# A change to a kernel

A Trainium2 kernel in Tile for eight cores. Each change is traced through the code before it is run; then its result is given, and at the end why.

## The inputs

From the reference program:

~~~python
D_MODEL = 1024
BATCH = 1
SEQ = 1024
DEPTH = 2
HEAD_DIM = 64
GROUP_WIDTH = D_MODEL // 4
MIX_WIDTH = 4 * GROUP_WIDTH
ML_HEADS = GROUP_WIDTH // HEAD_DIM
ML_CHUNK = 64
POOL_WINDOWS = (2, 4, 8, 16)
POOL_GROUPS = len(POOL_WINDOWS)
POOL_CH = GROUP_WIDTH // POOL_GROUPS
DIFF_HEADS = GROUP_WIDTH // HEAD_DIM
DIFF_QK_DIM = HEAD_DIM // 2
GQA_Q_HEADS = GROUP_WIDTH // HEAD_DIM
GQA_KV_HEADS = GQA_Q_HEADS // 2
GQA_GROUP = GQA_Q_HEADS // GQA_KV_HEADS
GRID_W = 64
ROPE_THETA = 10000.0
Q_BLOCK = 128
MEM_LEN = 256
CROSS_HEADS = 4
CROSS_HEAD_DIM = D_MODEL // CROSS_HEADS
D_FF = 256 * math.ceil(8 * D_MODEL / 3 / 256)
CONV_W = 3
EPS = 1e-6
IN_SIZES = (GROUP_WIDTH, GROUP_WIDTH, GROUP_WIDTH, GROUP_WIDTH, 4 * ML_HEADS,
            GROUP_WIDTH,
            DIFF_HEADS * 2 * DIFF_QK_DIM, DIFF_HEADS * 2 * DIFF_QK_DIM, DIFF_HEADS * HEAD_DIM,
            GQA_Q_HEADS * HEAD_DIM, GQA_KV_HEADS * HEAD_DIM, GQA_KV_HEADS * HEAD_DIM)
D_IN = sum(IN_SIZES)
~~~

The reference program's inputs, by name, type and shape, before any split over the cores:

~~~text
x: bfloat16 [1, 1024, 1024]
mem: bfloat16 [1, 256, 1024]
norm_mix: bfloat16 [2, 1024]
w_in: bfloat16 [2, 1024, 2576]
ml_bias_i: bfloat16 [2, 2, 4]
ml_bias_f: bfloat16 [2, 2, 4]
ml_norm: bfloat16 [2, 256]
pool_w: bfloat16 [2, 4, 64, 64]
pool_scale: bfloat16 [2, 256]
diff_qnorm: bfloat16 [2, 32]
diff_knorm: bfloat16 [2, 32]
diff_lambda: bfloat16 [2, 4, 32]
diff_subnorm: bfloat16 [2, 64]
gqa_qnorm: bfloat16 [2, 64]
gqa_knorm: bfloat16 [2, 64]
w_out: bfloat16 [2, 1024, 1024]
norm_cross: bfloat16 [2, 1024]
norm_mem: bfloat16 [2, 1024]
w_cq: bfloat16 [2, 1024, 1024]
w_ckv: bfloat16 [2, 1024, 2048]
cross_qnorm: bfloat16 [2, 256]
cross_knorm: bfloat16 [2, 256]
w_co: bfloat16 [2, 1024, 1024]
norm_ffn: bfloat16 [2, 1024]
w_ffn_in: bfloat16 [2, 1024, 5632]
ffn_conv: bfloat16 [2, 3, 2816]
ffn_conv_b: bfloat16 [2, 2816]
w_ffn_out: bfloat16 [2, 2816, 1024]
~~~

## The kernel

This version passes the check below. Parts that the changes do not touch are left out, as marked.

~~~python
import contextlib
import math
import numpy as np
import ml_dtypes
import concourse.bass as bass
from concourse import mybir
AF = mybir.ActivationFunctionType
OP = mybir.AluOpType
AX = mybir.AxisListType
BF = mybir.dt.bfloat16
F32 = mybir.dt.float32
HF = mybir.dt.float16
GROUPS = [list(range(8))]
ALL = ("core_a", "core_b", "hbm")
D = 1024
EPS = 1e-6
NEG = -1.0e30
WINS = (2, 4, 8, 16)
FF = 2816
NF = 22
NR = 3
RING = ["r0", "r1", "r2", "kv2", "w_o0", "w_o1", "w_b", "w_c", "w_d", "w_e", "r0", "r1", "r2", "kv2", "w_o0", "w_o1", "w_b"]
def input_shard_spec():
    return {
        "x": (None, ALL, None),
        "cross_knorm": (None, "hbm"),
    }
def _tables():
    pos = np.arange(1024, dtype=np.float32)
    inv = (np.float32(10000.0) ** (-np.arange(0, 32, 2, dtype=np.float32) / np.float32(32))).astype(np.float32)
    row = np.floor(pos / 64).astype(np.float32)
    col = pos - row * 64
    def cs(p):
        ang = p[:, None] * inv[None, :]
        c, s = np.cos(ang), np.sin(ang)
        return np.concatenate([c, c], 1), np.concatenate([-s, s], 1)
# ... lines 37 to 40 left out
    T = np.zeros((8, 9, 8, 8), np.float32)
    V = np.full((8, 9, 8), NEG, np.float32)
    H = np.zeros((8, 16, 8), np.float32)
    P = np.zeros((8, 8), np.float32)
# ... lines 45 to 63 left out
    A = np.zeros((8, 128, 4, 128), np.float32)
    E = np.zeros((128, 4, 16), np.float32)
# ... lines 66 to 80 left out
    I = np.eye(128, dtype=np.float32)
# ... lines 82 to 87 left out
def kernel(tc, ins, outs):
# ... lines 89 to 92 left out
    NPER = 576 + 72 + 128 + 8
    with tc.tile_pool(name="cst", bufs=1) as cst, \
            tc.tile_pool(name="wts", bufs=1) as wts, \
            tc.tile_pool(name="act", bufs=1) as act, \
            tc.tile_pool(name="wk", bufs=1) as wk, \
            contextlib.ExitStack() as stack:
        banks = {}
        def psum_phase(mid_bufs):
            stack.pop_all().close()
            banks["p"] = stack.enter_context(tc.tile_pool(name="ps", bufs=1, space=bass.MemoryType.PSUM))
            banks["mid"], banks["big"], banks["acc"] = mid_bufs, (8 - mid_bufs) // 2, 8 - mid_bufs
        def PS(shape, dt, name, tag):
            return banks["p"].tile(shape, dt, name=name, tag=tag, bufs=banks[tag])
        def P_(tag):
            return PS([128, 1024] if tag == "big" else [128, 512], F32, "p_" + tag, tag)
        def PT():
            return PS([128, 1024], HF, "p_tp", "mid")
# ... lines 110 to 112 left out
        x = act.tile([128, D], F32, name="x")
        xb0 = wk.tile([128, D], BF, name="xb", tag="hrow", bufs=2)
        dma(out=xb0[:], in_=ins["x"][0])
        nc.vector.tensor_copy(x[:], xb0[:])
        idh = cst.tile([128, 128], HF, name="idh")
        dma(out=idh[:], in_=t_ih[:, :])
        gmix = cst.tile([128, D], BF, name="gmix")
        dma(out=gmix[:], in_=ins["norm_mix"][0:1, :].to_broadcast([128, D]))
        def both(dst, src):
            dma(out=dst, in_=src.unsqueeze(0).to_broadcast([128] + list(src.shape)))
        def win_load(l, between=None):
            w = ins["w_in"][l].rearrange("(a p) n -> p a n", p=128)
            tl = {n: wts.tile([128, 8, c], BF, name="w_" + n) for n, c in (("a", 272), ("b", 512), ("c", 512), ("d", 512), ("e", 512), ("f", 256))}
            A = tl["a"]
            nc.sync.dma_start(out=A[:, :, 0:256], in_=w[:, :, 2320:2576])
            nc.sync.dma_start(out=A[:, :, 256:272], in_=w[:, :, 1024:1040])
            B = tl["b"]
# ... lines 130 to 135 left out
            C = tl["c"]
            nc.sync.dma_start(out=C[:], in_=w[:, :, 256:768])
            F = tl["f"]
            nc.sync.dma_start(out=F[:], in_=w[:, :, 1040:1296])
            E = tl["e"]
# ... lines 141 to 143 left out
        gb = cst.tile([128, 2, 192], BF, name="gb")
        smb = cst.tile([128, 2, 16], BF, name="smb")
        rope = wk.tile([128, 384], F32, name="rope", tag="cv0", bufs=2)
        cfm = cst.tile([128, 512], F32, name="cfm")
# ... lines 148 to 152 left out
        def gate_loads():
            both(smb[:, :, 0:8], ins["ml_bias_i"].rearrange("a d h -> a (d h)"))
            both(smb[:, :, 8:16], ins["ml_bias_f"].rearrange("a d h -> a (d h)"))
            dma(out=cfm[:, 0:256], in_=t_cf[:, 0:256])
        W0 = win_load(0, gate_loads)
        dma(out=cfm[:, 256:512], in_=t_cf[:, 256:512])
        Aown = cst.tile([128, 4, 128], HF, name="Aown")
        Aedge = cst.tile([128, 4, 16], HF, name="Aedge")
        dma(out=Aedge[:], in_=t_E[:, :].rearrange("p (g t) -> p g t", g=4))
        dma(out=Aown[:], in_=t_A[bass.ds(pid, 1), :, :].rearrange("a p (g t) -> (a p) g t", g=4))
        per = cst.tile([128, NPER], F32, name="per")
# ... lines 164 to 166 left out
        Hm = per[:, 648:776].rearrange("p (j r) -> p j r", j=16)
        Pm = per[:, 776:784]
        mb = [wk.tile([128, D], BF, name="memraw", tag="e", bufs=4) for _ in range(2)]
# ... lines 170 to 172 left out
        for l in range(2):
            wkv.append(wts.tile([128, 8, 256], BF, name="wkv", tag=("r0", "r1")[l]))
# ... lines 175 to 177 left out
        stg = cst.tile([128, 128], BF, name="stg")
        nc.vector.memset(stg[:], 0.0)
        idb = cst.tile([128, 128], BF, name="idb")
# ... lines 181 to 192 left out
        mln = cst.tile([128, 2, 256], BF, name="mln")
        psc = cst.tile([128, 2, 256], BF, name="psc")
        dsn = cst.tile([128, 2, 64], BF, name="dsn")
        dlm = cst.tile([128, 2, 128], BF, name="dlm")
        pw = cst.tile([128, 2, 2, 64], BF, name="pw")
# ... lines 198 to 203 left out
        stc = [cst.tile([88, 128], BF, name="stc", tag="stc", bufs=2) for _ in range(2)]
# ... lines 205 to 208 left out
        epst = cst.tile([128, 1], F32, name="epst")
        nc.vector.memset(epst[:], EPS)
        epsl = cst.tile([128, 2], F32, name="epsl")
        for l in range(2):
            nc.vector.memset(epsl[:, l:l + 1], EPS / (1.0 - LAM0[l]) ** 2)
        zer8 = cst.tile([8, 128], F32, name="zer8")
        nc.vector.memset(zer8[:], 0.0)
        one8 = cst.tile([8, 128], F32, name="one8")
        nc.vector.memset(one8[:], 1.0)
        cols = cst.tile([128, 128], F32, name="cols")
        ccol = cst.tile([128, 2, 88], F32, name="ccol")
        def late_cols():
            pt = PS([128, 1024], BF, "p_st", "mid")
            nc.tensor.transpose(pt[:, 0:128], stg[:], idb[:])
            nc.vector.tensor_copy(cols[:], pt[:, 0:128])
        def late_ccol():
            for l in range(2):
                pt = PS([128, 1024], BF, "p_st", "mid")
                nc.tensor.transpose(pt[:, 0:88], stc[l][:], idb[0:88, 0:88])
                nc.vector.tensor_copy(ccol[:, l, :], pt[:, 0:88])
        def col(nm, k):
            return cols[:, rows[nm] + k:rows[nm] + k + 1]
        def warm(n):
            t = P_("mid")
            for _ in range(n):
                m_ = nc.tensor.matmul(t[:], idh[:], Aown[:].rearrange("p g t -> p (g t)"), start=True, stop=True)
                tc.keep_in_program_order(m_)
        def rsqrt(dst, src, scale, eps=None):
            n = dst.shape[0]
            nc.scalar.activation(dst, src, AF.Ln, bias=epst[0:n, :] if eps is None else eps, scale=scale)
            nc.scalar.activation(dst, dst, AF.Exp, scale=-0.5)
        def bcl(ap, shape):
            return ap.to_broadcast(shape)
        def norm_rs(srcs):
            junk = wk.tile([128, D], HF, name="junk", tag="yT", bufs=2)
            s2 = wk.tile([128, 2], F32, name="s2")
            b2 = wk.tile([128, 1], F32, name="b2")
            rs = wk.tile([128, 1], F32, name="rs")
            for n in range(2):
                nc.scalar.activation(junk[:, n * 512:(n + 1) * 512], srcs[n], AF.Square, accum_out=s2[:, n:n + 1])
            nc.vector.tensor_scalar(b2[:], s2[:, 0:1], 1.0 / D, EPS, OP.mult, OP.add)
            nc.scalar.activation(rs[:], s2[:, 1:2], AF.Ln, bias=b2[:], scale=1.0 / D)
            nc.scalar.activation(rs[:], rs[:], AF.Exp, scale=-0.5)
            return rs
        def layer_norm_T(gain_row, dst, pos, last=False):
# ... lines 254 to 256 left out
            h = wk.tile([128, D], HF, name="h", tag="hrow", bufs=2)
# ... lines 258 to 269 left out
        GC = cst.tile([128, 2, 192], F32, name="GC")
        GS = cst.tile([128, 2, 192], F32, name="GS")
        def rope_gains(l):
            nc.vector.tensor_tensor(out=GC[:, l, :], in0=gb[:, l, :], in1=rope[:, 0:192], op=OP.mult)
            gv = gb[:, l, :].rearrange("p (a b c) -> p a b c", a=6, b=2)
            sv = rope[:, 192:384].rearrange("p (a b c) -> p a b c", a=6, b=2)
            ov = GS[:, l, :].rearrange("p (a b c) -> p a b c", a=6, b=2)
            for b in range(2):
                nc.vector.tensor_tensor(out=ov[:, :, b, :], in0=gv[:, :, 1 - b, :], in1=sv[:, :, b, :], op=OP.mult)
            for t in (GC, GS):
                nc.vector.tensor_scalar(t[:, l, 0:32], t[:, l, 0:32], 32.0 ** -0.5, None, OP.mult)
                nc.vector.tensor_scalar(t[:, l, 64:128], t[:, l, 64:128], 0.125, None, OP.mult)
        rope_gains(0)
        maskb = cst.tile([128, 2, 128], BF, name="maskb")
        nc.gpsimd.tensor_copy(maskb[:], maskneg)
        lam = cst.tile([128, 2], F32, name="lam")
        def late_lam():
            lt = wk.tile([128, 4, 32], F32, name="lt", tag="xn", bufs=2)
            dv = dlm[:].rearrange("p l (a b d) -> p (l a) b d", a=2, b=2)
            nc.vector.tensor_tensor(out=lt[:], in0=dv[:, :, 0, :], in1=dv[:, :, 1, :], op=OP.mult)
            ls = wk.tile([128, 4], F32, name="ls")
            nc.vector.tensor_reduce(out=ls[:], in_=lt[:], axis=AX.X, op=OP.add)
            nc.scalar.activation(ls[:], ls[:], AF.Exp)
            lsv = ls[:].rearrange("p (l a) -> p l a", a=2)
            nc.vector.tensor_tensor(out=lam[:], in0=lsv[:, :, 0], in1=lsv[:, :, 1], op=OP.subtract)
            for l in range(2):
                nc.vector.tensor_scalar(lam[:, l:l + 1], lam[:, l:l + 1], LAM0[l], None, OP.add)
        biasf = cst.tile([128, 2, 16], F32, name="biasf")
        nc.vector.tensor_copy(biasf[:], smb[:])
        ksl = act.tile([128, 8, 64], HF, name="ksl")
        qsl = act.tile([128, 4, 256], HF, name="qsl")
        gksl = act.tile([128, 2, 128], HF, name="gksl")
        gqsl = act.tile([128, 4, 2, 128], HF, name="gqsl")
# ... lines 303 to 305 left out
        pay1 = act.tile([128, 256], HF, name="pay1")
        pay1v = act.tile([128, 130], HF, name="pay1v")
        pay2 = act.tile([128, 512], HF, name="pay2")
        pay2v = act.tile([128, 260], HF, name="pay2v")
        pay3f = act.tile([128, 162], F32, name="pay3")
# ... lines 311 to 313 left out
        vml = act.tile([128, 4, 65], HF, name="vml")
        nc.gpsimd.memset(vml[:, :, 64:65], 1.0)
        glF = act.tile([128, 2, 8], F32, name="glF")
        glB = act.tile([128, 2, 8], F32, name="glB")
        nc.gpsimd.memset(glF[:], 0.0)
        nc.gpsimd.memset(glB[:], 0.0)
        aext = act.tile([128, 9, 8], F32, name="aext")
        nc.gpsimd.memset(aext[:], 0.0)
        n3 = act.tile([72, 128], BF, name="n3")
        sel3 = act.tile([72, 8], BF, name="sel3")
# ... lines 324 to 327 left out
        def gather(dst, src, pat="R p f -> S p R f"):
            with tc.collective(replica_groups=GROUPS, shared_outs=[dst], sems=1) as cc:
                (recv,) = cc.sems
                inc = cc.remote_dma_broadcast_einops(dst, src, remote_sem=recv, repeat=pat)
                cc.wait_inc(recv, inc, acquire=[dst])
        def gather2(*sets):
            with tc.collective(replica_groups=GROUPS, shared_outs=[d for st in sets for d, _ in st], sems=len(sets)) as cc:
                incs = []
                for sem, st in zip(cc.sems, sets):
                    incs.append(sum(cc.remote_dma_broadcast_einops(d, sr, remote_sem=sem, repeat="R p f -> S p R f") for d, sr in st))
                for sem, st, inc in zip(cc.sems, sets, incs):
                    cc.wait_inc(sem, inc, acquire=[d for d, _ in st])
        def mm8(out, lhs, rhs, pin=False):
            for a in range(8):
                m_ = nc.tensor.matmul(out, lhs(a), rhs(a), start=a == 0, stop=a == 7)
                if pin and a == 0:
                    tc.keep_in_program_order(m_)
        paycs = [act.tile([128, 512], HF, name="payc", tag=f"payc{l}") for l in range(2)]
        def ckv_gather(l):
            t = act.tile([128, 8, 512], HF, name="ckv", tag="ckv")
            gather(t[:], paycs[l][:])
            return t
        def memory_proj():
            mts = [wts.tile([128, 8, 256], HF, name="mt", tag="r2"), act.tile([128, 8, 256], HF, name="mt", tag="ff3")]
            for i in range(2):
                junk = wk.tile([128, D], HF, name="junk", tag="yT", bufs=2)
                ss = wk.tile([128, 1], F32, name="ss")
                nc.scalar.activation(junk[:], mb[i][:], AF.Square, accum_out=ss[:])
                rs = wk.tile([128, 1], F32, name="rs")
                rsqrt(rs[:], ss[:], 1.0 / D)
                mn = wk.tile([128, D], HF, name="mn", tag="hrow", bufs=2)
# ... lines 359 to 365 left out
            kn = act.tile([128, 4, 256], F32, name="kn", tag="ckv")
            ssk = act.tile([128, 4], F32, name="ssk")
            for l in range(2):
                for i in range(2):
                    p = P_("mid")
                    mm8(p[:, 0:256], lambda a: mts[l][:, a, i * 128:(i + 1) * 128], lambda a: wkv[l][:, a, :])
                    jk = wk.tile([128, 256], HF, name="jk", tag="jk", bufs=2)
# ... lines 373 to 375 left out
            ssa = act.tile([128, 8, 4], F32, name="ssa")
            gather(ssa[:], ssk[:])
            return kn, ssa
        def memory_keys(kn, ssa):
            sst = wk.tile([128, 4, 8], F32, name="sst")
            nc.vector.tensor_tensor(out=sst[:], in0=ssa[:].rearrange("p r j -> p j r"), in1=Pm.unsqueeze(1).to_broadcast([128, 4, 8]), op=OP.mult)
            rk = wk.tile([128, 4], F32, name="rk")
            nc.vector.tensor_reduce(out=rk[:], in_=sst[:], axis=AX.X, op=OP.add)
            rsqrt(rk[:], rk[:], 1.0 / 256)
            for l in range(2):
                knb = wk.tile([128, 2, 128], HF, name="knb")
                p = PT()
                for i in range(2):
                    nc.vector.tensor_scalar(knb[:, i, :], kn[:, l * 2 + i, 0:128], rk[:, l * 2 + i:l * 2 + i + 1], None, OP.mult)
                    nc.tensor.transpose(p[:, i * 128:(i + 1) * 128], knb[:, i, :], idh[:])
                nc.vector.tensor_scalar(paycs[l][:, 0:256], p[:, 0:256], col("kn", l), None, OP.mult)
        def norm_rope(parts, l):
            for src, n, wdt, off, dsts, lo in parts:
                G = n // wdt
                xn = wk.tile([128, 256], F32, name="xn", tag="xn", bufs=2)
                nc.scalar.activation(xn[:, 0:n], src, AF.Square)
                ss = wk.tile([128, 8], F32, name="qss", bufs=2)
# ... lines 398 to 401 left out
                t1 = wk.tile([128, 256], F32, name="t1", tag="t1", bufs=2)
                t2 = wk.tile([128, 256], F32, name="t2", tag="t2", bufs=2)
# ... lines 404 to 426 left out
        def layer(l, W):
            wA, wB, wC, wD, wE, wF = W
            lam0 = LAM0[l]
            wo = [wts.tile([128, 8, 512], BF, name="w_o", tag=t) for t in ("w_o0", "w_o1")]
            wq = [wts.tile([128, 8, 512], BF, name="w_q", tag=t) for t in ("w_b", "w_c")]
            wc = [wts.tile([128, 8, 512], BF, name="w_co", tag=t) for t in ("w_d", "w_e")]
# ... lines 433 to 436 left out
            def gated(**kw):
                d_ = nc.sync.dma_start(**kw)
                tc.add_manual_dep(d_.ins, gate[0].ins.name, mybir.DependencyInfo(mybir.DependencyClass.Sync, mybir.DependencyReason.DATA), reason="after the gathers")
            def ring_load(i):
                t = (act if RING[i] == "kv2" else wts).tile([128, 8, 512], BF, name="ring", tag=RING[i])
                load = gated if i < NR else nc.sync.dma_start
                ring[i] = t
                if i < 11:
                    load(out=t[:, :, 0:256], in_=wfi[:, :, i * 256:(i + 1) * 256])
                    load(out=t[:, :, 256:512], in_=wfi[:, :, FF + i * 256:FF + (i + 1) * 256])
                else:
                    n, f0 = divmod(i - 11, 3)
                    nf = min(8, NF - f0 * 8)
                    load(out=t[:, 0:nf, :], in_=wfo[:, f0 * 8:f0 * 8 + nf, n * 512:(n + 1) * 512])
            hT = wk.tile([128, 8, 128], HF, name="hT")
            xg = wk.tile([128, D], F32, name="xg", tag="a4")
# ... lines 453 to 455 left out
            hTl = wk.tile([128, 8, 128], HF, name="hTl", tag="yT", bufs=2)
            hh = wk.tile([128, D], HF, name="hh", tag="hrow", bufs=2)
            nc.vector.tensor_scalar(hh[:, 0:512], xg[:, 0:512], rs[:], None, OP.mult)
            nc.scalar.mul(hh[:, 512:1024], xg[:, 512:1024], rs[:])
            hl = wk.tile([128, D], HF, name="hl", tag="hrow", bufs=2)
# ... lines 461 to 501 left out
            kv1 = act.tile([128, 8, 256], HF, name="kv1", tag="ff1")
            kv1v = act.tile([128, 8, 130], HF, name="kv1v")
# ... lines 504 to 517 left out
            kv2 = act.tile([128, 8, 512], HF, name="kv2", tag="kv2")
            kv2v = act.tile([128, 8, 260], HF, name="kv2v")
# ... lines 520 to 524 left out
            qTg = wk.tile([128, 8, 128], HF, name="qTg")
            qTd = wk.tile([128, 8, 128], HF, name="qTd")
            qTm = wk.tile([128, 8, 128], HF, name="qTm", tag="hT")
            def transposed(dstT, src, s0, ns, pin=False):
                p = PT()
                for s_ in range(ns):
                    t_ = nc.tensor.transpose(p[:, s_ * 128:(s_ + 1) * 128], src[:, (s0 + s_) * 128:(s0 + s_ + 1) * 128], idh[:])
                    if pin and s_ == 0:
                        tc.keep_in_program_order(t_)
                nc.scalar.copy(dstT[:, s0:s0 + ns, :].rearrange("p a b -> p (a b)"), p[:, 0:ns * 128])
            y = act.tile([128, D], HF, name="y")
            gv = pA[:, 256:272].rearrange("p (d t h) -> p t d h", d=2, t=2)
            bv = biasf[:, l, :].rearrange("p (t d h) -> p t d h", t=2, d=2)
            gl = wk.tile([128, 2, 2, 4], F32, name="gl")
            nc.vector.tensor_tensor(out=gl[:], in0=gv, in1=bv, op=OP.add)
            lfp = gl[:, 1].rearrange("p d h -> p (d h)")
            ab = wk.tile([128, 8], F32, name="ab")
# ... lines 542 to 544 left out
            lf = wk.tile([128, 8], F32, name="lf")
# ... lines 546 to 557 left out
            br = wk.tile([8, 128], F32, name="br")
            nc.vector.tensor_tensor_scan(br[:], pR[0:8, 128:256], zer8[:], 0.0, OP.add, OP.add)
            ar = wk.tile([8, 2, 128], F32, name="ar", tag="sf")
            nc.vector.tensor_tensor(out=ar[:, 0, :], in0=pR[0:8, 0:128], in1=br[:], op=OP.subtract)
            gA = wk.tile([8, 2], F32, name="gA")
            nc.vector.tensor_copy(gA[:, 0:1], br[:, 127:128])
            cml = wk.tile([8, 128], F32, name="cml")
            nc.vector.tensor_tensor_scan(cml[:], ar[:, 0, :], ar[:, 0, :], NEG, OP.max, OP.max)
            nc.vector.tensor_copy(gA[:, 1:2], cml[:, 127:128])
            nA = wk.tile([8, 1], F32, name="nA")
            nc.vector.tensor_scalar(nA[:], gA[:, 1:2], -1.0, None, OP.mult)
            nc.scalar.activation(ar[:, 1, :], ar[:, 0, :], AF.Exp, bias=nA[:])
            def back(rowsrc, n, name):
                rv = wk.tile([8, n, 128], F32, name="rv", tag="rv")
                (nc.vector if n == 2 else nc.gpsimd).tensor_copy(rv[:], rowsrc[:, :, ::-1])
                pb = P_("mid")
                for j in range(n):
                    t_ = nc.tensor.transpose(pb[:, j * 16:j * 16 + 8], rowsrc[:, j, :], idf[0:8, 0:8])
                    if j == 0 and n == 2:
                        tc.keep_in_program_order(t_)
                    nc.tensor.transpose(pb[:, j * 16 + 8:j * 16 + 16], rv[:, j, :], idf[0:8, 0:8])
                nat = wk.tile([128, n, 8], F32, name=name)
                pv = pb[:, 0:16 * n].rearrange("p (j w) -> p j w", j=n)
                nc.vector.tensor_copy(nat[:, :, 0:4], pv[:, :, 0:4])
                nc.vector.tensor_copy(nat[:, :, 4:8], pv[:, :, 12:16])
                return nat
# ... lines 584 to 587 left out
            kml = wk.tile([128, 4, 64], HF, name="kml")
            nc.scalar.mul(kml[:].rearrange("p h e -> p (h e)"), pC[:, 0:256], 0.125)
            nc.scalar.copy(vml[:, :, 0:64], pC[:, 256:512].rearrange("p (h e) -> p h e", h=4))
            u = wk.tile([128, 256], HF, name="u")
# ... lines 592 to 597 left out
            qd = wk.tile([128, 4, 2, 64], HF, name="qd")
            for d in range(2):
                nc.scalar.copy(qd[:, :, d, :], pEE[:, 0:256].rearrange("p (h e) -> p h e", h=4))
            og = wk.tile([128, 256], F32, name="og")
# ... lines 602 to 605 left out
            kw = wk.tile([128, 4, 2, 64], HF, name="kw")
# ... lines 607 to 611 left out
            dg = wk.tile([8, 2, 8], F32, name="dg")
# ... lines 613 to 620 left out
            mlxf = act.tile([128, 8, 162], F32, name="mlx", tag="ff2")
            gather(mlxf[:], pay3f[:])
            mlx = mlxf[:].bitcast(HF)
            def g_scores(hc, pin=False):
# ... lines 625 to 633 left out
                ng = wk.tile([128, 2], F32, name="ng", bufs=3)
                nc.vector.tensor_reduce(out=ng[:, 0:1], in_=pm[:], axis=AX.X, op=OP.max, negate=True)
                ep = wk.tile([128, 1024], HF, name="ep", tag="e", bufs=4)
                nc.scalar.activation(ep[:], pm[:], AF.Exp, bias=ng[:, 0:1], accum_out=ng[:, 1:2])
                return ep, ng
            def g_out(hc, ep, ng):
# ... lines 640 to 642 left out
                eT = wk.tile([128, 1024], HF, name="eT", tag="e", bufs=4)
# ... lines 644 to 652 left out
            def head_norm(dst, src, gain, mulc=1.0, eps=None):
                sq = wk.tile([128, 4, 64], F32, name="hsq", tag="t1", bufs=2)
                nc.scalar.activation(sq[:], src[:], AF.Square)
                hg = wk.tile([128, 4, 64], F32, name="hg", tag="t2", bufs=2)
                nc.gpsimd.tensor_tensor(out=hg[:], in0=src[:], in1=gain, op=OP.mult)
                s4 = wk.tile([128, 4], F32, name="s4", bufs=2)
                nc.vector.tensor_reduce(out=s4[:], in_=sq[:], axis=AX.X, op=OP.add)
                rsqrt(s4[:], s4[:], 1.0 / 64 / mulc ** 2, eps)
                nc.vector.tensor_tensor(out=dst, in0=hg[:], in1=s4[:].unsqueeze(2).to_broadcast([128, 4, 64]), op=OP.mult)
            negm = wk.tile([128, 8], F32, name="negm")
            def d_max(hc):
                pm = P_("big")
                for half in range(2):
                    nc.tensor.matmul(pm[:, half * 512:(half + 1) * 512], qTd[:, hc, :], kv2[:, half * 4:half * 4 + 4, (hc // 2) * 128:(hc // 2) * 128 + 128], start=True, stop=True)
                return nc.vector.tensor_reduce(out=negm[:, hc:hc + 1], in_=pm[:], axis=AX.X, op=OP.max, negate=True)
            def d_shift(g):
                for j in range(2):
                    nc.vector.tensor_copy(qsl[:, 2 * g:2 * g + 2, j * 192 + 32:j * 192 + 33], negm[:, 4 * g:4 * g + 4].rearrange("p (s j) -> p s j", j=2)[:, :, j:j + 1])
                transposed(qTm, qsv, 4 * g, 4)
            od = wk.tile([128, 4, 64], F32, name="od")
            def d_exp(hc):
                pe = P_("big")
                for kb in range(8):
                    nc.tensor.matmul(pe[:, kb * 128:(kb + 1) * 128], kv2[:, kb, (hc // 2) * 128:(hc // 2) * 128 + 128], qTm[:, hc, :], start=True, stop=True)
                e = wk.tile([128, 1024], HF, name="e", tag="e", bufs=4)
                nc.scalar.activation(e[:], pe[:], AF.Exp)
                return e
            def d_out(hc, e):
                h, c = hc // 2, hc % 2
                pa = P_("mid")
                for kb in range(8):
                    nc.tensor.matmul(pa[:, 0:65], e[:, kb * 128:(kb + 1) * 128], kv2v[:, kb, h * 65:h * 65 + 65], start=kb == 0, stop=kb == 7)
                rc = wk.tile([128, 1], F32, name="rc", bufs=2)
                nc.vector.reciprocal(rc[:], pa[:, 64:65])
                if c == 0:
                    nc.vector.tensor_scalar(od[:, h, :], pa[:, 0:64], rc[:], None, OP.mult)
                else:
                    nc.vector.tensor_scalar(rc[:], rc[:], lam[:, l:l + 1], -1.0, OP.mult, OP.mult)
                    nc.vector.scalar_tensor_tensor(od[:, h, :], pa[:, 0:64], rc[:], od[:, h, :], OP.mult, OP.add)
            psum_phase(2)
            G = {}
# ... lines 694 to 715 left out
            tmp = wk.tile([128, 9, 8, 8], F32, name="Tg", tag="cv0", bufs=2)
            nc.gpsimd.tensor_copy(aext[:, 0:8, :], gax[:, :, 8:16])
            gg = wk.tile([128, 8, 8], F32, name="gg")
            nc.gpsimd.tensor_copy(gg[:], gx.rearrange("p r h -> p h r"))
            nc.gpsimd.tensor_tensor(out=tmp[:].rearrange("p i h k -> p i (h k)"), in0=Tt.rearrange("p i h k -> p i (h k)"), in1=gg[:].rearrange("p h r -> p (h r)").unsqueeze(1).to_broadcast([128, 9, 64]), op=OP.mult)
            val = wk.tile([128, 9, 8], F32, name="val")
            nc.vector.tensor_reduce(out=val[:], in_=tmp[:], axis=AX.X, op=OP.add)
            nc.gpsimd.tensor_tensor(out=val[:], in0=val[:], in1=aext[:], op=OP.add)
            nc.gpsimd.tensor_tensor(out=val[:], in0=val[:], in1=Vm, op=OP.add)
            mp = wk.tile([128, 8], F32, name="mp")
            nc.vector.tensor_reduce(out=mp[:], in_=val[:].rearrange("p i h -> p h i"), axis=AX.X, op=OP.max)
            nc.vector.tensor_tensor(out=val[:], in0=val[:], in1=mp[:].unsqueeze(1).to_broadcast([128, 9, 8]), op=OP.subtract)
            nc.scalar.activation(val[:], val[:], AF.Exp)
            fs = wk.tile([128, 8, 4], F32, name="fs")
            nc.gpsimd.tensor_copy(fs[0:64], val[0:64, 0:8, 0:4])
            nc.gpsimd.tensor_copy(fs[64:128], val[64:128, 0:8, 4:8])
            cp = act.tile([128, 8, 4, 65], HF, name="cp", tag="ff3")
            for r in range(8):
                nc.gpsimd.tensor_tensor(out=cp[:, r], in0=mlx[:, r, 0:260].rearrange("p (h e) -> p h e", h=4), in1=fs[:, r].unsqueeze(2).to_broadcast([128, 4, 65]), op=OP.mult)
            dgm = wk.tile([8, 8], F32, name="dgm")
            nc.vector.tensor_tensor(out=dgm[:], in0=mp[0:8, :], in1=idf[0:8, 0:8], op=OP.mult)
            mpr = wk.tile([8, 1], F32, name="mpr")
            nc.vector.tensor_reduce(out=mpr[:], in_=dgm[:], axis=AX.X, op=OP.add)
            nM = wk.tile([8, 128], F32, name="nM")
            nc.vector.tensor_scalar(nM[:], cml[:], mpr[:], -1.0, OP.max, OP.mult)
            sf = wk.tile([8, 3, 128], F32, name="sf", tag="sf")
            nc.scalar.activation(sf[:, 0, :], nM[:], AF.Exp, bias=mpr[:])
            nc.vector.tensor_tensor(out=sf[:, 1, :], in0=nM[:], in1=br[:], op=OP.subtract)
            nc.vector.tensor_tensor(out=sf[:, 2, :], in0=nM[:], in1=cml[:], op=OP.add)
            nc.scalar.activation(sf[:, 1:3, :], sf[:, 1:3, :], AF.Exp)
            d_shift(0)
            d_max(4)
            E = {}
            kT = wk.tile([128, 2, 128], HF, name="kT")
            mqT = wk.tile([128, 4, 128], HF, name="mqT")
# ... lines 751 to 754 left out
            for h in range(4):
                nc.tensor.transpose(p[:, 256 + h * 128:384 + h * 128], qd[:, h].rearrange("p d e -> p (d e)"), idh[:])
            nc.scalar.copy(kT[:].rearrange("p a b -> p (a b)"), p[:, 0:256])
            nc.scalar.copy(mqT[:].rearrange("p a b -> p (a b)"), p[:, 256:768])
            ncr = wk.tile([8, 128], F32, name="ncr")
            nc.vector.tensor_scalar(n3[0:8, :], cml[:], -1.0, None, OP.mult)
# ... lines 761 to 764 left out
            for hd in range(8):
                if hd % 4 == 0:
                    nc.tensor.matmul(pM[:, hd * 128:hd * 128 + 512], idb[:], maskb[:, hd // 4, :].unsqueeze(1).to_broadcast([128, 4, 128]), start=True, stop=False)
                rhs = n3[:] if hd < 4 else n3[:, ::-1]
                nc.tensor.matmul(pM[:, hd * 128:(hd + 1) * 128], sel3[:, hd:hd + 1].to_broadcast([72, 128]), rhs, start=False, stop=hd % 4 == 3)
            ex = wk.tile([128, 8, 128], HF, name="ex", tag="cv0", bufs=2)
            for hd in range(8):
# ... lines 772 to 777 left out
            for h in range(4):
                b = (h % 2) * 64
                o = (h % 2) * 512 + (h // 2) * 128
                nc.tensor.matmul(pQ[:, o:o + 128], kT[b:b + 64, h // 2, :], mqT[b:b + 64, h, :], start=True, stop=True)
            wx = wk.tile([128, 8, 128], HF, name="wx", tag="cv0", bufs=2)
            wxv = wx[:].rearrange("p (d hh hp) t -> p hp d hh t", d=2, hh=2)
# ... lines 784 to 787 left out
            for hd in range(8):
                o = (hd // 4) * 512 + (hd % 4) * 65
                nc.tensor.matmul(pI[:, o:o + 65], wx[:, hd, :], vml[:, hd % 4, :], start=True, stop=True)
            nI = wk.tile([128, 2, 4, 65], F32, name="nI", tag="cv0", bufs=2)
            nc.scalar.copy(nI[:].rearrange("p d h e -> p d (h e)"), pI[:].rearrange("p (d c) -> p d c", d=2)[:, :, 0:260])
            d_max(6)
            E[2] = d_exp(2)
# ... lines 795 to 799 left out
            def start_sum(pos, n):
                tc.keep_in_program_order(nc.tensor.matmul(pos[n][:], idf, x[:, n * 512:(n + 1) * 512], start=True, stop=False))
            po = [PS([128, 512], F32, "p_acc", "acc") for _ in range(2)]
            start_sum(po, 0)
# ... lines 804 to 807 left out
            def d_exp1(hc):
                e = wk.tile([128, 1024], HF, name="e", tag="e", bufs=4)
                for half in range(2):
                    pe = P_("mid")
                    for kb in range(4):
                        k_ = half * 4 + kb
                        nc.tensor.matmul(pe[:, kb * 128:(kb + 1) * 128], kv2[:, k_, (hc // 2) * 128:(hc // 2) * 128 + 128], qTm[:, hc, :], start=True, stop=True)
                    nc.scalar.activation(e[:, half * 512:(half + 1) * 512], pe[:], AF.Exp)
                return e
            yT = wk.tile([128, 8, 128], HF, name="yT", tag="yT", bufs=2)
            def proj_cols(a0, na, last=False):
                p = PT()
                for a in range(a0, a0 + na):
                    nc.tensor.transpose(p[:, (a - a0) * 128:(a - a0 + 1) * 128], y[:, a * 128:(a + 1) * 128], idh[:])
                warm(1)
                (nc.vector.tensor_copy if last else nc.scalar.copy)(yT[:, a0:a0 + na, :].rearrange("p a t -> p (a t)"), p[:, 0:na * 128])
                for n in range(2):
                    for a in range(a0, a0 + na):
                        nc.tensor.matmul(po[n][:], yT[:, a, :], wo[n][:, a, :], start=False, stop=last and a == a0 + na - 1)
            sfn = back(sf[:], 3, "sfn")
            E[4] = d_exp1(4)
            pX = [P_("mid") for _ in range(2)]
            for hd in range(4):
                d, h = hd // 4, hd % 4
                for r in range(8):
                    nc.tensor.matmul(pX[d][:, h * 65:h * 65 + 65], mqT[d * 64:d * 64 + 64, h, :], cp[d * 64:d * 64 + 64, r, h, :], start=r == 0, stop=r == 7)
            d_out(3, E[3])
            E[5] = d_exp1(5)
            for hd in range(4, 8):
                d, h = hd // 4, hd % 4
                for r in range(8):
                    nc.tensor.matmul(pX[d][:, h * 65:h * 65 + 65], mqT[d * 64:d * 64 + 64, h, :], cp[d * 64:d * 64 + 64, r, h, :], start=r == 0, stop=r == 7)
            for d in range(2):
                nc.gpsimd.tensor_tensor(out=nI[:, d], in0=nI[:, d], in1=sfn[:, 2, d * 4:d * 4 + 4].unsqueeze(2).to_broadcast([128, 4, 65]), op=OP.mult)
            nc.gpsimd.tensor_tensor(out=og[:], in0=og[:], in1=mln[:, l, :], op=OP.mult)
            nd = wk.tile([128, 2, 4, 65], F32, name="nd", tag="a4")
            for d in range(2):
                nc.vector.tensor_tensor(out=nd[:, d], in0=pX[d][:, 0:260].rearrange("p (h e) -> p h e", h=4), in1=sfn[:, 0, d * 4:d * 4 + 4].unsqueeze(2).to_broadcast([128, 4, 65]), op=OP.mult)
            nc.vector.tensor_tensor(out=nd[:], in0=nd[:], in1=nI[:], op=OP.add)
            dn = wk.tile([128, 2, 4], F32, name="dn")
            nc.vector.scalar_tensor_tensor(dn[:], nd[:, :, :, 64], -1.0, nd[:, :, :, 64], OP.mult, OP.max)
# ... lines 849 to 851 left out
            pP = P_("mid")
            for g in range(4):
                nc.tensor.matmul(pP[(g % 2) * 64:(g % 2) * 64 + 64, (g // 2) * 128:(g // 2) * 128 + 128], u[:, g * 64:(g + 1) * 64], Aown[:, g, :], start=True, stop=True)
            hx = wk.tile([128, 2, 16, 8], F32, name="hx", tag="t2", bufs=2)
            for gp in range(2):
                nc.gpsimd.tensor_tensor(out=hx[:, gp], in0=mlx[:, :, 260 + gp * 16:276 + gp * 16].rearrange("p r j -> p j r"), in1=Hm, op=OP.mult)
            hs = wk.tile([128, 2, 16], F32, name="hs")
            nc.vector.tensor_reduce(out=hs[:], in_=hx[:], axis=AX.X, op=OP.add)
            plT = wk.tile([128, 2, 128], HF, name="plT")
            pPv = pP[:, 0:256].rearrange("p (g t) -> p g t", g=2)
            nc.vector.tensor_copy(plT[:, :, 8:120], pPv[:, :, 8:120])
            nc.vector.tensor_tensor(out=plT[:, :, 0:8], in0=pPv[:, :, 0:8], in1=hs[:, :, 0:8], op=OP.add)
            nc.vector.tensor_tensor(out=plT[:, :, 120:128], in0=pPv[:, :, 120:128], in1=hs[:, :, 8:16], op=OP.add)
            d_out(4, E[4])
            E[7] = d_exp1(7)
            hm = wk.tile([128, 2, 4, 64], F32, name="hm", tag="yT", bufs=2)
            for d in range(2):
                nc.vector.tensor_tensor(out=hm[:, d], in0=nd[:, d, :, 0:64], in1=dn[:, d].unsqueeze(2).to_broadcast([128, 4, 64]), op=OP.mult)
            ha = wk.tile([128, 4, 64], F32, name="ha", tag="xn", bufs=2)
            nc.vector.tensor_tensor(out=ha[:], in0=hm[:, 0], in1=hm[:, 1], op=OP.add)
            d_out(5, E[5])
            for par in range(2):
                pY = P_("mid")
                for gp in range(2):
                    g = gp * 2 + par
                    b = par * 64
                    nc.tensor.matmul(pY[:, gp * 64:(gp + 1) * 64], plT[b:b + 64, gp, :], pw[b:b + 64, l, gp, :], start=True, stop=True)
                yv = y[:, 256:512].rearrange("p (gp gi e) -> p gp gi e", gp=2, gi=2)[:, :, par, :]
                sv = psc[:, l, :].rearrange("p (gp gi e) -> p gp gi e", gp=2, gi=2)[:, :, par, :]
                nc.vector.tensor_tensor(out=yv, in0=pY[:, 0:128].rearrange("p (a b) -> p a b", a=2), in1=sv, op=OP.mult)
            d_out(6, E[6])
            d_out(7, E[7])
            head_norm(y[:, 0:256].rearrange("p (h e) -> p h e", h=4), ha, og[:].rearrange("p (h e) -> p h e", h=4))
            head_norm(y[:, 512:768].rearrange("p (h e) -> p h e", h=4), od, dsn[:, l, :].unsqueeze(1).to_broadcast([128, 4, 64]), 1.0 - lam0, epsl[:, l:l + 1])
            ring_load(3)
            proj_cols(6, 2)
            proj_cols(2, 2)
# ... lines 889 to 894 left out
            proj_cols(0, 2)
            proj_cols(4, 2, last=True)
            warm(6)
            ring_load(4)
            ring_load(5)
            hT2 = wk.tile([128, 8, 128], HF, name="hT")
            layer_norm_T(rows["norm_cross"] + 8 * l, hT2[:], po)
            q4T = wk.tile([128, 4, 2, 128], HF, name="q4T", tag="yT", bufs=2)
            pcs = []
            prT = wk.tile([128, 8, 128], HF, name="prT", tag="e", bufs=4)
            pqs = []
            for n in range(2):
                pq = P_("mid")
                for a in range(8):
                    m_ = nc.tensor.matmul(pq[:], hT2[:, a, :], wq[n][:, a, :], start=a == 0, stop=a == 7)
                    if a == 0 and n == 1:
                        tc.keep_in_program_order(m_)
                pqs.append(pq)
            ring_load(6)
            ring_load(7)
            nms, qps = [], []
            for n in range(2):
                pq = pqs[n]
                q4 = wk.tile([128, 512], HF, name="q4", tag="hrow", bufs=2)
                sc2 = wk.tile([128, 2], F32, name="sc2", bufs=2)
                nm = wk.tile([128, 2], F32, name="nm", bufs=2)
                nc.vector.tensor_copy(q4[:], pq[:])
                for j in range(2):
                    jk = wk.tile([128, 256], HF, name="jk2", tag="jk", bufs=2)
                    nc.scalar.activation(jk[:], pq[:, j * 256:(j + 1) * 256], AF.Square, accum_out=sc2[:, j:j + 1])
                p = PT()
                for a in range(4):
                    nc.tensor.transpose(p[:, a * 128:(a + 1) * 128], q4[:, a * 128:(a + 1) * 128], idh[:])
                qps.append((p, sc2, nm))
            for n in range(2):
                p, sc2, nm = qps[n]
# ... lines 931 to 933 left out
                nc.vector.tensor_scalar(sc2[:], sc2[:], 1.0 / 16, None, OP.mult)
                pc = P_("mid")
                pcs.append(pc)
                for h in range(2 * n, 2 * n + 2):
                    for j in range(2):
                        nc.tensor.matmul(pc[:, (h % 2) * 256:(h % 2 + 1) * 256], q4T[:, h, j, :], ckv[:, 2 * h + j, 0:256], start=j == 0, stop=j == 1)
                nms.append((nm, sc2))
            pos = [PS([128, 512], F32, "p_acc", "acc") for _ in range(2)]
            for n in range(2):
                start_sum(pos, n)
            for n in range(2):
                nm, sc2 = nms[n]
                nc.vector.tensor_reduce(out=nm[:], in_=pcs[n][:].rearrange("p (h m) -> p h m", h=2), axis=AX.X, op=OP.max, negate=True)
                nc.vector.tensor_tensor(out=nm[:], in0=nm[:], in1=sc2[:], op=OP.mult)
                pr = wk.tile([128, 2, 256], HF, name="pr", tag="e", bufs=4)
                for j in range(2):
                    sm = wk.tile([128, 1], F32, name="sm", bufs=2)
# ... lines 951 to 956 left out
                for a in range(4):
                    nc.tensor.transpose(p[:, a * 128:(a + 1) * 128], prf[:, a * 128:(a + 1) * 128], idh[:])
                warm(2)
                nc.vector.tensor_copy(prT[:, 4 * n:4 * n + 4, :].rearrange("p a t -> p (a t)"), p[:, 0:512])
            oT = wk.tile([128, 8, 128], HF, name="oT", tag="yT", bufs=2)
            for n in range(2):
                pO = P_("mid")
                for r in range(4 * n, 4 * n + 4):
                    for i in range(2):
                        nc.tensor.matmul(pO[:, (r % 4) * 128:(r % 4 + 1) * 128], ckv[:, r, 256 + i * 128:384 + i * 128], prT[:, (r // 2) * 2 + i, :], start=i == 0, stop=i == 1)
                o_, i_ = oT[:, 4 * n:4 * n + 4, :].rearrange("p a t -> p (a t)"), pO[:]
                if n == 0:
                    nc.scalar.copy(o_, i_)
                else:
                    nc.vector.tensor_copy(o_, i_)
            for q_ in range(2):
                for n in range(2):
                    for a in range(4 * q_, 4 * q_ + 4):
                        nc.tensor.matmul(pos[n][:], oT[:, a, :], wc[n][:, a, :], start=False, stop=a == 7)
            warm(6)
            if l == 0:
                for j in range(2):
# ... lines 979 to 981 left out
            hTu = wk.tile([128, 8, 128], HF, name="hT")
            hTg = wk.tile([128, 8, 130], HF, name="hTg", tag="a4")
            layer_norm_T(rows["norm_ffn"] + 8 * l, hTu[:], pos, True)
            tc.keep_in_program_order(nc.scalar.preload_act_table_set("silu_and_others"))
            pay4 = wk.tile([128, 2, 8], HF, name="pay4")
            for j in range(2):
                nc.vector.tensor_copy(pay4[:, j, :], hTu[:, :, 127 * j])
            edg = act.tile([128, 8, 16], HF, name="edg")
# ... lines 990 to 993 left out
            for j in range(2):
                et = wk.tile([128, 8, 8], F32, name="et")
                nc.vector.tensor_tensor(out=et[:], in0=edg[:, :, (1 - j) * 8:(1 - j) * 8 + 8].rearrange("p r a -> p a r"), in1=Hm[:, 8 * j, :].unsqueeze(1).to_broadcast([128, 8, 8]), op=OP.mult)
                es = wk.tile([128, 8], F32, name="es")
                nc.vector.tensor_reduce(out=es[:], in_=et[:], axis=AX.X, op=OP.add)
                nc.vector.tensor_copy(hTg[:, :, 129 * j], es[:])
            hid = act.tile([128, NF, 128], HF, name="hid", tag="ff3")
            gps, ups = {}, {}
            def ffn_us(k):
                t = P_("mid")
                ups[2 * k], ups[2 * k + 1] = t[:, 0:256], t[:, 256:512]
                for i in range(2 * k, min(2 * k + 2, 11)):
                    ffn_up(i)
            def ffn_gs(k):
                for i in range(2 * k, min(2 * k + 2, 11)):
                    gps[i] = P_("mid")[:]
                    ffn_gate(i)
            def ffn_up(i):
                for j in range(2):
                    mm8(ups[i][:, j * 128:(j + 1) * 128], lambda a: ring[i][:, a, 256 + j * 128:384 + j * 128], lambda a: hTu[:, a, :], pin=i + j > 0)
            def ffn_gate(i):
                for j in range(2):
                    mm8(gps[i][:, j * 130:(j + 1) * 130], lambda a: ring[i][:, a, j * 128:(j + 1) * 128], lambda a: hTg[:, a, :], pin=True)
                t0 = wk.tile([128, 2, 128], F32, name="cv", tag="cv0", bufs=2)
# ... lines 1018 to 1023 left out
                sl = wk.tile([128, 2, 128], HF, name="sl", bufs=2)
# ... lines 1025 to 1035 left out
            def ffn_out(c0, nc_):
                n, o = divmod(c0, 512)
                po = P_("mid")
                for f in range(NF):
                    nc.tensor.matmul(po[:, 0:nc_], hid[:, f, :], ring[11 + n * 3 + f // 8][:, f % 8, o:o + nc_], start=f == 0, stop=f == NF - 1)
                if l == 0 and n == 1:
                    warm(7)
                return po
# ... lines 1044 to 1050 left out
            for c0, n_, tag in pieces:
                po = ffn_out(c0, n_)
                xo = wk.tile([128, n_], BF, name="xo", tag="e", bufs=4)
                nc.vector.tensor_tensor(out=xo[:], in0=x[:, c0:c0 + n_], in1=po[:, 0:n_], op=OP.add)
                xos.append(xo)
                fulls.append(wts.tile([128, 8, n_], BF, name="full", tag=tag))
# ... lines 1057 to 1068 left out
~~~

## The check

Each version is built for the chip and then run in the instruction-level simulator with its race detector on. The run must end, and the outputs must be finite and agree with the reference within bounds. A version can fail by a data race, a semaphore race, a deadlock, NaN or inf, wrong values, a read of memory that it has not written, or a refusal by the build. The simulator fills memory that was never written with NaN and refuses most reads of bytes that still belong to an earlier tile. Tile gives a tile its slot at its first write; tiles of one tag take their slots in the order in which the code first writes them, while other ready work may be reordered; a deadlock over slots is found when the kernel is built.

## Change 1, to the kernel above

~~~diff
--- before.py
+++ after.py
@@ -815,24 +815,38 @@
                     nc.scalar.activation(e[:, half * 512:(half + 1) * 512], pe[:], AF.Exp)
                 return e
             yT = wk.tile([128, 8, 128], HF, name="yT", tag="yT", bufs=2)
-            def proj_cols(a0, na, last=False):
+            def tr_cols(a0, na, copy):
                 p = PT()
                 for a in range(a0, a0 + na):
                     nc.tensor.transpose(p[:, (a - a0) * 128:(a - a0 + 1) * 128], y[:, a * 128:(a + 1) * 128], idh[:])
-                warm(1)
-                (nc.vector.tensor_copy if last else nc.scalar.copy)(yT[:, a0:a0 + na, :].rearrange("p a t -> p (a t)"), p[:, 0:na * 128])
+                copy(yT[:, a0:a0 + na, :].rearrange("p a t -> p (a t)"), p[:, 0:na * 128])
+            def mm_cols(a0, na, last=False):
                 for n in range(2):
                     for a in range(a0, a0 + na):
                         nc.tensor.matmul(po[n][:], yT[:, a, :], wo[n][:, a, :], start=False, stop=last and a == a0 + na - 1)
             sfn = back(sf[:], 3, "sfn")
             E[4] = d_exp1(4)
-            pX = [P_("mid") for _ in range(2)]
+            pX = [P_("mid")]
             for hd in range(4):
                 d, h = hd // 4, hd % 4
                 for r in range(8):
                     nc.tensor.matmul(pX[d][:, h * 65:h * 65 + 65], mqT[d * 64:d * 64 + 64, h, :], cp[d * 64:d * 64 + 64, r, h, :], start=r == 0, stop=r == 7)
+            pP = P_("mid")
+            for g in range(4):
+                nc.tensor.matmul(pP[(g % 2) * 64:(g % 2) * 64 + 64, (g // 2) * 128:(g // 2) * 128 + 128], u[:, g * 64:(g + 1) * 64], Aown[:, g, :], start=True, stop=True)
+            hx = wk.tile([128, 2, 16, 8], F32, name="hx", tag="t2", bufs=2)
+            for gp in range(2):
+                nc.gpsimd.tensor_tensor(out=hx[:, gp], in0=mlx[:, :, 260 + gp * 16:276 + gp * 16].rearrange("p r j -> p j r"), in1=Hm, op=OP.mult)
+            hs = wk.tile([128, 2, 16], F32, name="hs")
+            nc.vector.tensor_reduce(out=hs[:], in_=hx[:], axis=AX.X, op=OP.add)
+            plT = wk.tile([128, 2, 128], HF, name="plT")
+            pPv = pP[:, 0:256].rearrange("p (g t) -> p g t", g=2)
+            nc.vector.tensor_copy(plT[:, :, 8:120], pPv[:, :, 8:120])
+            nc.vector.tensor_tensor(out=plT[:, :, 0:8], in0=pPv[:, :, 0:8], in1=hs[:, :, 0:8], op=OP.add)
+            nc.vector.tensor_tensor(out=plT[:, :, 120:128], in0=pPv[:, :, 120:128], in1=hs[:, :, 8:16], op=OP.add)
             d_out(3, E[3])
             E[5] = d_exp1(5)
+            pX.append(P_("mid"))
             for hd in range(4, 8):
                 d, h = hd // 4, hd % 4
                 for r in range(8):
@@ -849,51 +863,40 @@
             nc.vector.tensor_tensor(out=dn[:], in0=dn[:], in1=sfn[:, 1, :].rearrange("p (d h) -> p d h", d=2), op=OP.max)
             nc.vector.reciprocal(dn[:], dn[:])
             E[6] = d_exp1(6)
-            pP = P_("mid")
-            for g in range(4):
-                nc.tensor.matmul(pP[(g % 2) * 64:(g % 2) * 64 + 64, (g // 2) * 128:(g // 2) * 128 + 128], u[:, g * 64:(g + 1) * 64], Aown[:, g, :], start=True, stop=True)
-            hx = wk.tile([128, 2, 16, 8], F32, name="hx", tag="t2", bufs=2)
-            for gp in range(2):
-                nc.gpsimd.tensor_tensor(out=hx[:, gp], in0=mlx[:, :, 260 + gp * 16:276 + gp * 16].rearrange("p r j -> p j r"), in1=Hm, op=OP.mult)
-            hs = wk.tile([128, 2, 16], F32, name="hs")
-            nc.vector.tensor_reduce(out=hs[:], in_=hx[:], axis=AX.X, op=OP.add)
-            plT = wk.tile([128, 2, 128], HF, name="plT")
-            pPv = pP[:, 0:256].rearrange("p (g t) -> p g t", g=2)
-            nc.vector.tensor_copy(plT[:, :, 8:120], pPv[:, :, 8:120])
-            nc.vector.tensor_tensor(out=plT[:, :, 0:8], in0=pPv[:, :, 0:8], in1=hs[:, :, 0:8], op=OP.add)
-            nc.vector.tensor_tensor(out=plT[:, :, 120:128], in0=pPv[:, :, 120:128], in1=hs[:, :, 8:16], op=OP.add)
+            pY = P_("mid")
+            for par in range(2):
+                for gp in range(2):
+                    b = par * 64
+                    o = (par * 2 + gp) * 64
+                    nc.tensor.matmul(pY[:, o:o + 64], plT[b:b + 64, gp, :], pw[b:b + 64, l, gp, :], start=True, stop=True)
+            nc.vector.tensor_tensor(out=y[:, 256:512].rearrange("p (gp gi e) -> p gp gi e", gp=2, gi=2), in0=pY[:, 0:256].rearrange("p (gi gp e) -> p gp gi e", gp=2, gi=2), in1=psc[:, l, :].rearrange("p (gp gi e) -> p gp gi e", gp=2, gi=2), op=OP.mult)
             d_out(4, E[4])
             E[7] = d_exp1(7)
+            tr_cols(6, 2, nc.vector.tensor_copy)
             hm = wk.tile([128, 2, 4, 64], F32, name="hm", tag="yT", bufs=2)
             for d in range(2):
                 nc.vector.tensor_tensor(out=hm[:, d], in0=nd[:, d, :, 0:64], in1=dn[:, d].unsqueeze(2).to_broadcast([128, 4, 64]), op=OP.mult)
             ha = wk.tile([128, 4, 64], F32, name="ha", tag="xn", bufs=2)
             nc.vector.tensor_tensor(out=ha[:], in0=hm[:, 0], in1=hm[:, 1], op=OP.add)
             d_out(5, E[5])
-            for par in range(2):
-                pY = P_("mid")
-                for gp in range(2):
-                    g = gp * 2 + par
-                    b = par * 64
-                    nc.tensor.matmul(pY[:, gp * 64:(gp + 1) * 64], plT[b:b + 64, gp, :], pw[b:b + 64, l, gp, :], start=True, stop=True)
-                yv = y[:, 256:512].rearrange("p (gp gi e) -> p gp gi e", gp=2, gi=2)[:, :, par, :]
-                sv = psc[:, l, :].rearrange("p (gp gi e) -> p gp gi e", gp=2, gi=2)[:, :, par, :]
-                nc.vector.tensor_tensor(out=yv, in0=pY[:, 0:128].rearrange("p (a b) -> p a b", a=2), in1=sv, op=OP.mult)
+            mm_cols(6, 2)
+            tr_cols(2, 2, nc.scalar.copy)
             d_out(6, E[6])
             d_out(7, E[7])
+            mm_cols(2, 2)
             head_norm(y[:, 0:256].rearrange("p (h e) -> p h e", h=4), ha, og[:].rearrange("p (h e) -> p h e", h=4))
             head_norm(y[:, 512:768].rearrange("p (h e) -> p h e", h=4), od, dsn[:, l, :].unsqueeze(1).to_broadcast([128, 4, 64]), 1.0 - lam0, epsl[:, l:l + 1])
             ring_load(3)
-            proj_cols(6, 2)
-            proj_cols(2, 2)
             if l == 0:
                 memory_keys(*mem_)
                 ckv_next[0] = ckv_gather(0)
                 rope_gains(1)
                 late_ccol()
             ckv = ckv_next[0]
-            proj_cols(0, 2)
-            proj_cols(4, 2, last=True)
+            tr_cols(0, 2, nc.scalar.copy)
+            mm_cols(0, 2)
+            tr_cols(4, 2, nc.vector.tensor_copy)
+            mm_cols(4, 2, last=True)
             warm(6)
             ring_load(4)
             ring_load(5)
~~~

### Trace

1. The hunks in order.
 - `proj_cols` splits into `tr_cols` (one `PT()`, tag "mid", transposes of `y`, copy into `yT`) and `mm_cols` (matmuls of `yT` and `wo` into `po`). Its `warm(1)` goes.
 - `pX` is built one tile at a time: `pX[0]`, later `pX.append(P_("mid"))`.
 - The `pP`, `hx`, `hs`, `plT` block moves up to between the two `pX` loops.
 - The two `pY` tiles, one per `par`, become one. Columns are `o = (par * 2 + gp) * 64`, with a single vector multiply into `y[:, 256:512]`, placed before `d_out(4, E[4])`.
 - `tr_cols(6, 2, ...)` comes before `hm`. `mm_cols(6, 2)` and `tr_cols(2, 2, ...)` come after `d_out(5)`, and `mm_cols(2, 2)` after `d_out(7)`. The 0 and 4 columns stay after `head_norm`, now as pairs.

2. Is `y` written before each transpose? `tr_cols(6, 2)` reads `y[:, 768:1024]`, the one quarter with no printed writer. The diff's context shows that the three lines omitted around `E[6]` hold the `dn` max, the reciprocal and `E[6]` itself, so none of them writes `y`. The writer is presumably `g_out`, whose body and calls are left out. The call sites must lie above this hunk, since every line from `sfn` to `tr_cols(6, 2, ...)` is now visible. A Tile dependency then orders it. `tr_cols(2, 2)` reads 256:512, written by the new single multiply. `tr_cols(0, 2)` and `tr_cols(4, 2)` read 0:256 and 512:768 after both `head_norm` calls.

3. Does the accumulation into `po` keep its shape? Both versions run the columns 6, 2, 0, 4. `start_sum` opens with `start=True`, and every `mm_cols` uses `start=False`. The stop falls at a = 5 of `mm_cols(4, 2, last=True)`, so the first, middle and last trips add the same products as before.

4. Tag "yT", `bufs=2`. Earlier `hm` was written first and `yT` second; now `yT` is written at `tr_cols(6, 2)` and `hm` next. Could the pair block each other? `yT` takes a slot freed by `junk` or `hTl`, whose readers come earlier. `hm` takes the other and is released by `ha`. The next tile of the tag would be `junk` inside the layer norm, after `mm_cols(4, 2, last=True)`, when neither is needed. Two live tiles fit two slots.

5. "mid" slots. Lines 795 to 799 are left out, so the count in force there is not printed; `po` needs at least two "acc" banks, and six "mid" banks would fit with it. The order of first writes is now `pb`, two `pe` of `d_exp1(4)`, `pX[0]`, `pP`, `pa` of `d_out(3)`, two `pe`, `pX[1]`, two `pe`, `pY`, `pa`, two `pe`, `p`, `pa`, `p`, `pa`, `pa`. Long-lived ones are `pX[0]` and `pX[1]`, held until the two `nd` multiplies. From `pX[0]` to `pX[1]` there are six tiles, and the four between have readers that depend on nothing later: `pP` on `plT`, `pa` on `od`, `pe` on `E[5]`. No cycle appears.

6. The moved pool block reads `u`, `Aown`, `mlx` and `Hm`. `mlx` is gathered above and already read by `cp`; `u` is written before the attention part. `hx` keeps its place in tag "t2" ahead of the `hg` tiles. `plT` is filled in three spans, 0:8, 8:120 and 120:128, covering all 128 columns before `pY` reads it. The `pP` matmuls contract over all 128 partitions and differ only in output partitions 0-63 and 64-127, which are column tiles, so they may share a bank.

7. Indices of the merged `pY`. par 0, gp 0: o = 0; par 0, gp 1: o = 64; par 1, gp 0: o = 128; par 1, gp 1: o = 192. The read view `"p (gi gp e) -> p gp gi e"` has gi = par outermost, so (gp, gi) reads column (gi*2+gp)*64, which matches. `y` and `psc` use (gp gi e), the same channels as the old `[:, :, par, :]`. Only one vector input is in PSUM. The values would be right if the writes were.

8. Which array rows do those four matmuls use? The operands are `plT[b:b + 64, gp, :]` and `pw[b:b + 64, l, gp, :]` with `b = par * 64`. For par 0 the contraction lies on partitions 0-63, row tile 0; for par 1 on 64-127, row tile 64. The output is `pY[:, o:o + 64]`, all 128 partitions of one 2 KiB bank (256 fp32 columns, 1 KiB used). So two different row tiles write the same bank in all four quadrants, at 64 columns each.

9. Is anything ordering par 0, gp 1 against par 1, gp 0? They stand back to back on TensorE, touch disjoint columns, and no engine comes between them; the vector read follows all four. The old code took a fresh `P_("mid")` for each `par`, so each row tile had its own bank. The Trainium skill's PSUM page says that different row tiles may not access the same bank at the same time, that the ISA does not restrict it, and that TensorE writes from two row tiles of one tiling mode into one bank and quadrant raise the collision error at four or more columns. Its TensorE page says that matmuls on distinct row groups run concurrently, starting about 4 ns apart; starting and finishing in program order therefore does not keep their writes apart. Tile leaves two TensorE instructions at queue order only and excepts exactly this case from its bank safety.

10. Do neighbouring uses show the same sharing? `pQ` puts h % 2, hence partitions b = 0 or 64, at columns 0 or 512, separate banks of a "big" tile. `pX[d]` gives d = 0 and d = 1 separate tiles. Both keep row tiles in separate banks; only the new `pY` mixes them. The suspicion stands.

11. The removed `warm(1)` wrote only a scratch bank that nobody read, so no wait of consequence goes with it. The new copies (vector for 6 and 4, scalar for 2 and 0) read PSUM and write SBUF in fp16, which is legal.

12. Weighing: slots, tags, indices and order of `y` and `po` close. The one fault is the pair of row tiles in the single `pY` bank, present on any schedule that leaves the four matmuls adjacent, and in both layers. The forecast is that the race check reports a PSUM bank conflict between the par 0 and par 1 matmuls.

Verdict before the run: it fails with a data race (chance of passing: 7 in 100).

### Result

The version failed with a data race.

~~~text
concourse.bass_interp.WorkerRaceCondition: Worker process crashed during simulation: 2 (exit code 1), 4 (exit code 1), 5 (exit code 1), 6 (exit code 1)
Worker 2 raised bass_rust.PsumBankConflict: PSUM bank conflict (core 1): PE WRITE(p_mid_1196) and the earlier PE WRITE(p_mid_1196) both use PSUM bank 7, partitions 0-31, and nothing orders them: the earlier instruction is PE instruction #915 and engine PE is only synchronized with PE instructions through #823. PSUM collision: two Tensor Engine matmuls from different row tiles (stationary operands at SBUF partitions 0 and 64, tiling mode 64x128) write the same PSUM bank quadrant (partitions 0-127 and 0-127) without ordering. The PE array runs different row tiles of one tiling mode concurrently; [cut]
Prior Instruction I-1198 :  PE Matmult out=[dt.float32@p_mid_1196_set+64:[[512, 128], [1, 64]]] in=[dt.bfloat16@pw_182_set+64:[[256, 64], [1, 64]], dt.float16@plT_1109_set+128:[[256, 64], [1, 128]]] start_tensor_calc=True stop_tensor_calc=True tile_size=(64, 128) tile_position=(0, 0) ldweights=False  layer=timed_kernel
Current Instruction I-1199 :  PE Matmult out=[dt.float32@p_mid_1196_set+128:[[512, 128], [1, 64]]] in=[dt.bfloat16@pw_182_set+16384:[[256, 64], [1, 64]], dt.float16@plT_1109_set+16384:[[256, 64], [1, 128]]] start_tensor_calc=True stop_tensor_calc=True tile_size=(64, 128) tile_position=(64, 0) ldweights=False  layer=timed_kernel
Prior Instruction Traceback:
File "kernel.py", line 1069, in kernel
layer(0, W0)
File "kernel.py", line 871, in layer
nc.tensor.matmul(pY[:, o:o + 64], plT[b:b + 64, gp, :], pw[b:b + 64, l, gp, :], start=True, stop=True)
~~~

## Trying a fix

Steps 8 and 9 found this fault: I-1198 (offset 64, tile_position (0, 0)) and I-1199 (offset 128, tile_position (64, 0)) write p_mid_1196 in bank 7. A repair must give each `par` its own bank; no other printed place shares one.

~~~diff
--- before.py
+++ after.py
@@ -864,11 +864,12 @@
             nc.vector.reciprocal(dn[:], dn[:])
             E[6] = d_exp1(6)
-            pY = P_("mid")
             for par in range(2):
+                pY = P_("mid")
                 for gp in range(2):
                     b = par * 64
-                    o = (par * 2 + gp) * 64
-                    nc.tensor.matmul(pY[:, o:o + 64], plT[b:b + 64, gp, :], pw[b:b + 64, l, gp, :], start=True, stop=True)
-            nc.vector.tensor_tensor(out=y[:, 256:512].rearrange("p (gp gi e) -> p gp gi e", gp=2, gi=2), in0=pY[:, 0:256].rearrange("p (gi gp e) -> p gp gi e", gp=2, gi=2), in1=psc[:, l, :].rearrange("p (gp gi e) -> p gp gi e", gp=2, gi=2), op=OP.mult)
+                    nc.tensor.matmul(pY[:, gp * 64:(gp + 1) * 64], plT[b:b + 64, gp, :], pw[b:b + 64, l, gp, :], start=True, stop=True)
+                yv = y[:, 256:512].rearrange("p (gp gi e) -> p gp gi e", gp=2, gi=2)[:, :, par, :]
+                sv = psc[:, l, :].rearrange("p (gp gi e) -> p gp gi e", gp=2, gi=2)[:, :, par, :]
+                nc.vector.tensor_tensor(out=yv, in0=pY[:, 0:128].rearrange("p (a b) -> p a b", a=2), in1=sv, op=OP.mult)
             d_out(4, E[4])
             E[7] = d_exp1(7)
~~~

Each `par` now writes its own "mid" tile, so the two row tiles use different banks unless a slot is reused, and reuse waits for the vector read. The pool block stays at its early place. One more "mid" tile is taken, but its reader depends on nothing later, so a deadlock is unlikely. A second fault in the moved transposes or in the left-out writer of `y[:, 768:1024]` could still show; the trace makes that improbable. Chance of passing: 90 in 100.

The patched version passed the check.

The patched version passed, which confirms that separate tiles for the two `par` values remove the conflict; it was not run on a chip. This cures the fault. It gives up the change's single `pY` tile and single multiply, and keeps the rest. "A repair must give each `par` its own bank" is too strong: ordering the second row tile's writes after the first's would also do.

## Why change 1 failed

The rule comes from the Trainium skill's PSUM page: two TensorE writes from different row tiles of one tiling mode must not go to one PSUM bank and quadrant unordered, and error 1004 was measured for such writes at four or more fp32 columns. A chip would thus be harmed too. Before the change, a fresh `P_("mid")` for each `par` protected these lines, since two live tiles never share a bank.

The trace in hindsight. Steps 8 and 9 decided it and hold: the operands' start partitions give two row tiles, and step 9 asked about exactly the pair reported.

Step 2 ("presumably `g_out`") rests on left-out lines; step 5 leaves the "mid" count open because lines 795 to 799 are not printed. Of step 12's "in both layers", the failing run shows only `layer(0, W0)`, where it stopped.

The patched version keeps the moved pool block and the `tr_cols`/`mm_cols` split and passes the check, so the doubts of steps 2 to 6 about slots, order and `po` are settled for the simulator.

To carry over. When outputs that had a PSUM tile each are merged into one bank, check the start partition of each matmul's operands: short contractions that start at different partitions, such as 0 and 64 here, are in different row tiles, and if they are of one tiling mode, as here, neither disjoint columns nor TensorE queue order makes their writes to one bank and quadrant safe.
